# A change to a kernel

A Trainium2 kernel in raw Bass. Each change is traced through the code before it is run; then its result is given, and at the end why.

## The inputs

From the reference program:

~~~python
D_MODEL = 1024
BATCH = 1
SEQ = 512
DEPTH = 1
DEC_BATCH = 8
DEC_SEQ = 16
PAST_LEN = 512
CHUNK = 64
Q_BLOCK = 128
HEAD_DIM = 64
A_HEADS = 8
A_KV_HEADS = 2
A_REP = A_HEADS // A_KV_HEADS
IDX_HEADS = 4
IDX_DIM = 64
TOPK_MAX = 256
B_HEADS = 8
N_BRANCH = 2
ROPE_THETA = 10000.0
N_EXPERTS = 16
N_GROUPS = 4
EXP_PER_GROUP = N_EXPERTS // N_GROUPS
TOP_K = 2
D_EXPERT = 512
RMS_EPS = 1e-6
A_WIDTH = A_HEADS * HEAD_DIM
B_WIDTH = B_HEADS * HEAD_DIM
IN_SIZES = (A_WIDTH, A_KV_HEADS * HEAD_DIM, A_KV_HEADS * HEAD_DIM, IDX_HEADS * IDX_DIM, IDX_DIM,
            IDX_HEADS, B_WIDTH, B_WIDTH, B_WIDTH, N_BRANCH * D_MODEL)
N_IN = sum(IN_SIZES)
kernel_name = "hybrid_dsa_stickbreak_moe_stream_step"
_drawn_inputs = setup_inputs
def setup_inputs(seed: int = 0) -> dict:
    key = jax.random.key(seed)
    ks = jax.random.split(key, 24)
    def nrm(k, shape, scale):
        return jax.random.normal(k, shape, jnp.float32) * scale
    return {
        "x_prompt": nrm(ks[0], (BATCH, SEQ, D_MODEL), 1.0),
        "x_sample": nrm(ks[1], (DEC_BATCH, DEC_SEQ, D_MODEL), 1.0),
        "cache_a_k": nrm(ks[2], (DEPTH, DEC_BATCH, PAST_LEN, A_KV_HEADS, HEAD_DIM), 1.0),
        "cache_a_v": nrm(ks[3], (DEPTH, DEC_BATCH, PAST_LEN, A_KV_HEADS, HEAD_DIM), 1.0),
        "cache_idx_k": nrm(ks[4], (DEPTH, DEC_BATCH, PAST_LEN, IDX_DIM), 1.0),
        "cache_b_k": nrm(ks[5], (DEPTH, DEC_BATCH, PAST_LEN, B_HEADS, HEAD_DIM), 1.0),
        "cache_b_v": nrm(ks[6], (DEPTH, DEC_BATCH, PAST_LEN, B_HEADS, HEAD_DIM), 1.0),
        "c_prompt": nrm(ks[7], (BATCH, D_MODEL), 1.0),
        "c_sample": nrm(ks[8], (DEC_BATCH, D_MODEL), 1.0),
        "norm1_g": 1.0 + nrm(ks[9], (DEPTH, D_MODEL), 0.02),
        "norm2_g": 1.0 + nrm(ks[10], (DEPTH, D_MODEL), 0.02),
        "w_ada": nrm(ks[11], (DEPTH, D_MODEL, 6 * D_MODEL), 0.5 * D_MODEL ** -0.5),
        "b_ada": nrm(ks[12], (DEPTH, 6 * D_MODEL), 0.01),
        "w_in": nrm(ks[13], (DEPTH, D_MODEL, N_IN), D_MODEL ** -0.5),
        "qn_g": 1.0 + nrm(ks[14], (DEPTH, HEAD_DIM), 0.02),
        "kn_g": 1.0 + nrm(ks[15], (DEPTH, HEAD_DIM), 0.02),
        "w_branch_a": nrm(ks[16], (DEPTH, A_WIDTH, D_MODEL), A_WIDTH ** -0.5),
        "w_branch_b": nrm(ks[17], (DEPTH, B_WIDTH, D_MODEL), B_WIDTH ** -0.5),
        "w_out": nrm(ks[18], (DEPTH, D_MODEL, D_MODEL), D_MODEL ** -0.5),
        "w_router": nrm(ks[19], (D_MODEL, N_EXPERTS), D_MODEL ** -0.5),
        "b_router": nrm(ks[20], (N_EXPERTS,), 0.01),
        "w_exp_gate": nrm(ks[21], (DEPTH, N_EXPERTS, D_MODEL, D_EXPERT), D_MODEL ** -0.5),
        "w_exp_up": nrm(ks[22], (DEPTH, N_EXPERTS, D_MODEL, D_EXPERT), D_MODEL ** -0.5),
        "w_exp_down": nrm(ks[23], (DEPTH, N_EXPERTS, D_EXPERT, D_MODEL), D_EXPERT ** -0.5),
    }
def setup_inputs(seed=0):
    import zlib
    import numpy as np
    out = dict(_drawn_inputs(seed))
    spreads = {}
    factors = {'norm1_g': 2.948, 'qn_g': 8.0, 'kn_g': 3.014}
    for name, (base, spread) in spreads.items():
        noise = np.random.default_rng([zlib.crc32(name.encode()), seed]).standard_normal(out[name].shape)
        drawn = base * np.exp(spread * noise) if base else spread * noise
        out[name] = __import__('jax').numpy.asarray(drawn.astype(out[name].dtype))
    for name, factor in factors.items():
        out[name] = (out[name] * factor).astype(out[name].dtype)
    return out
~~~

## The kernel

This version passes the check below. Parts that the changes do not touch are left out, as marked.

~~~python
from contextlib import ExitStack
import numpy as np
import concourse.bass as bass
from concourse import mybir
F32 = mybir.dt.float32
BF16 = mybir.dt.bfloat16
I32 = mybir.dt.int32
U32 = mybir.dt.uint32
ALU = mybir.AluOpType
ACT = mybir.ActivationFunctionType
X = mybir.AxisListType.X
P = 128
# ... lines 13 to 15 left out
DEC_B, DEC_S, PAST = 8, 16, 512
NT = SEQ // P + DEC_B * DEC_S // P
TOK = NT * P
SMP = NT - 1
# ... lines 20 to 24 left out
NE, NG, EPG = 16, 4, 4
# ... lines 26 to 39 left out
UNIT = 64
UNITS = NE + 2 * TOK // UNIT
# ... lines 42 to 47 left out
O_QB = O_F + 5120
O_KB = O_QB + 2560
O_VB = O_KB + 2560
O_VA = O_VB + 2560
O_OA = O_VA + 640
# ... lines 53 to 59 stand in the diff
O_ST = O_MB + 960
O_TMP = O_ST + 180
N_TMP = 9830
MEM = O_TMP + N_TMP
def host_constants():
# ... lines 65 to 68 left out
    own = (i[:, None] // DEC_S) == (i[None, :] // DEC_S)
    own_batch = np.where(own, 0.0, OUT_OF_REACH).astype(np.float32)
    cf = np.zeros((P, NCF), np.float32)
    cf[:, 0:512] = np.concatenate([ident, neg_tri, neg_ones, own_batch], 1)
    cf[:, 512:528] = np.arange(16)
    cf[:, 528:544] = np.arange(16) // EPG
    cf[:, 544:544 + UNITS] = np.arange(UNITS)
# ... lines 76 to 83 stand in the diff
    cf[:, c + UNITS + 1 + P] = i // UNIT
    cb = np.zeros((P, NCB), np.float32)
    cb[:, 0:128] = ident
    cb[:, 128:256] = np.where(i[:, None] < i[None, :], 0.0, -BIG)
    cb[:, 256:384] = np.where((i[None, :] // CHUNK) <= (i[:, None] // CHUNK), 0.0, -BIG)
# ... lines 89 to 100 left out
    return {
        "const_f": cf,
# ... lines 103 to 105 left out
def build(nc, a, o, scratch):
    ctx = ExitStack()
    with ctx:
        def sem(name):
            return ctx.enter_context(nc.semaphore(name))
        mem = ctx.enter_context(nc.sbuf_tensor("mem", [P, MEM], F32))
        ps = ctx.enter_context(nc.psum_tensor("ps", [P, 8 * 512], F32))
        def view(at, n, pat=None, **dims):
            v = mem[:, at:at + n]
            return v if pat is None else v.rearrange(pat, **dims)
        def bview(at, n, pat=None, **dims):
            v = mem[:, at:at + n // 2].bitcast(BF16)
            return v if pat is None else v.rearrange(pat, **dims)
# ... lines 119 to 124 left out
        slab_no = {s: n for n, s in enumerate(slabs)}
# ... lines 126 to 139 left out
        assert O_QB + 2 * SLAB <= O_OA
        x1 = view(O_H, 5120, "p (t n) -> p t n", t=NT)
        ident = view(O_CF, 128)
        neg_tri = view(O_CF + 128, 128)
        neg_ones = view(O_CF + 256, 128)
        own_batch = view(O_CF + 384, 128)
        iota_e = view(O_CF + 512, 16)
        group_e = view(O_CF + 528, 16)
# ... lines 148 to 157 stand in the diff
        before_b = bview(O_CB + 192, 128)
        ones_b = bview(O_CB + 256, 128)
        pick_b = bview(O_CB + 320, 1024, "p (b n) -> p b n", b=DEC_B)
        newmask_b = bview(O_CB + 832, 1024, "p (b n) -> p b n", b=DEC_B)
        mb_at = {1: 0, 2: 128, 3: 320, 4: 576}
        mask_bias = {q: bview(O_MB + mb_at[q], P * (q + 1)) for q in (1, 2, 3)}
        mask_bias[SMP] = bview(O_MB + mb_at[4], SKEYS)
# ... lines 165 to 177 left out
        assert 3 * P + 16 + 2 * KD * NCOND <= 6 * P
        m9 = view(O_OA + 1280 + 16 * P, 12 * P, "p (i n) -> p i n", i=12)
        s9T = view(O_OA + 1280 + 28 * P, KD * 32, "p (k n) -> p k n", k=KD)
        assert 1280 + 28 * P + KD * 32 <= 5120
        ht = [view(O_TMP + 1024 * i, 1024) for i in range(2)]
        c9 = view(O_TMP + 6144, 1024)[0:NCOND]
        s9 = view(O_TMP + 7168, 1024)[0:NCOND]
        NTK = 15 * HD + IH
        tok = view(O_TMP, 5 * NTK, "p (t n) -> p t n", t=NT)
        t0 = O_TMP + 5 * NTK
# ... lines 188 to 192 left out
        score = {q: view(O_TMP + sc_at[q], P * (q + 1)) for q in (1, 2, 3)}
        score[SMP] = view(O_TMP + sc_at[4], SKEYS + SPAD)
        O_IX = O_TMP + 1152 + SKEYS + SPAD
# ... lines 196 to 198 left out
        assert O_IX + 2560 + 5120 <= MEM
        prob = [view(O_TMP + 1024 * i, 640) for i in range(2)]
        probT = [view(O_TMP + 2048 + 1024 * i, 640, "p (c q) -> p c q", q=P) for i in range(2)]
        prob_g = [view(O_TMP + 1024 * i, 1024, "p (g s) -> p g s", g=AKV) for i in range(2)]
        probT_g = [view(O_TMP + 2048 + 1024 * i, 1024, "p (g s) -> p g s", g=AKV) for i in range(2)]
        assert 4096 <= O_IX + 2560 - O_TMP
# ... lines 205 to 209 left out
        ebuf_s = [view(O_TMP + 640 * i, SKEYS) for i in range(2)]
        att_s = [view(O_TMP + 1280 + 640 * i, SKEYS) for i in range(2)]
        esum = [view(O_TMP + 6144 + 384 * i, 384) for i in range(2)]
        zrows = [view(O_TMP + 2560 + SKEYS * i, SKEYS) for i in range(2)]
        ob_rows = [view(O_TMP + 6912 + P * i, P) for i in range(2)]
        kcT = [view(O_F + 2048 * i, 2048, "p (j s) -> p j s", j=NPAIR) for i in range(2)]
        qb_bd = view(O_F + 4096, 1024, "p (b j c) -> p b j c", b=DEC_B, j=NPAIR)
        g1 = {False: view(O_TMP, 1024), True: view(O_TMP + 1024, 1024)}
        bc2 = {False: view(O_TMP + 2048, 2048), True: view(O_TMP + 4096, 2048)}
        g2 = {False: view(O_TMP + 2048, 1024), True: view(O_TMP + 3072, 1024)}
        gated = [view(O_TMP + 6144 + 512 * i, 512) for i in range(2)]
        sg = [[view(O_TMP + 7168 + 640 * i + 320 * j, 320) for j in range(2)] for i in range(2)]
        gb = [[view(O_TMP + 8448 + 640 * i + 320 * j, 320) for j in range(2)] for i in range(2)]
        h2 = [view(O_TMP + 7168 + 1024 * i, 1024) for i in range(2)]
# ... lines 224 to 226 left out
        rt = O_TMP + 4096
        R3 = {}
        for n, name in enumerate("lg aff bi ing bm oh1 oh2 pr sb t1 t2".split()):
# ... lines 230 to 233 left out
        for n, name in enumerate("p q r s m1 u v m2".split()):
# ... lines 235 to 242 left out
        gidx = view(rt, 5); eidx = view(rt + 5, 10, "p (t i) -> p t i", t=NT)
        rmx = view(rt + 15, 5); rsm = view(rt + 20, 5); rrc = view(rt + 25, 5)
        aw = [view(rt + 30 + 5 * i, 5) for i in range(2)]
        den = view(rt + 40, 5); rden = view(rt + 45, 5)
# ... lines 247 to 255 stand in the diff
        sel_b = bview(rt + 290, 80, "p (t e) -> p t e", t=NT)
        found = view(rt + 330, 2 * NT * UNITS, "p (c j) -> p c j", j=UNITS)
        over = view(rt + 330, NE * 9, "p (e k) -> p e k", k=9)
        assert rt + 330 + 2 * NT * UNITS <= O_TMP + 7168
        ids = view(st, 2 * (UNITS + TOK // UNIT + 2), "p (j a) -> p j a", a=2).bitcast(U32)
# ... lines 261 to 263 left out
        unit_w = view(st + 130, UNITS + TOK // UNIT)
        assert 130 + UNITS + TOK // UNIT <= 180
        mw_at = [SLAB * (slab_no[("bra",)] % NSLAB), SLAB * (slab_no[("brb",)] % NSLAB), O_QB, O_QB + SLAB,
                 SLAB * (slab_no[("wo", 0)] % NSLAB), SLAB * (slab_no[("wo", 1)] % NSLAB), O_F, O_QB + 2 * SLAB, O_TMP + N_TMP - SLAB]
        assert O_QB + 3 * SLAB <= 33792 and rt + 330 <= O_TMP + N_TMP - SLAB
        mw = [view(i, SLAB) for i in mw_at]
        hx = view(O_TMP, HALF)
        hxT = view(O_TMP + 512, HALF, "p (c r) -> p c r", r=P)
        sil = [view(O_TMP + 1024 + 128 * i, 128) for i in range(2)]
        hid = [view(O_TMP + 1280 + 128 * i, 128) for i in range(2)]
        hidT = [view(O_TMP + 1536 + 128 * i, 128) for i in range(2)]
        yj = view(33792, HALF)
        ysum = [view(1024 * t, 1024) for t in range(NT)]
        zeros = view(O_TMP + 8470, 1024)
# ... lines 278 to 288 left out
        def out_rows(name, t):
            p_, s_ = rows2[name]
            return s_[0:P, :] if t == SMP else p_[P * t:P * (t + 1), :]
        def by_k(w, c, n, k=KD):
            return w[:, c:c + n].rearrange("(k p) n -> p k n", k=k)
        def slab_moves(s, n):
# ... lines 295 to 318 left out
            return [(v[:, w], a[n_][0, s[1]].rearrange("(c p) h d -> p c (h d)", p=P))
                    for w, n_ in enumerate(("cache_b_k", "cache_b_v"))]
        slab_ld = [sem(f"slab_loaded{i}") for i in range(NSLAB)]
        slab_used = sem("slab_used")
        landed, total = [], [0] * NSLAB
        for n, s in enumerate(slabs):
# ... lines 325 to 327 left out
        def plan(key, slot, own_signal=False):
            place[key] = (slot, used[slot])
            used[slot] += 1
            if not own_signal:
                used_full[slot] += 1
                nfull[key] = used_full[slot]
# ... lines 334 to 397 left out
        for j in range(NPAIR):
            plan(("bO", j), 6 + j % 2, own_signal=True)
        marks["a"] = list(used)
        for b in range(DEC_B):
            plan(("kaT", b), b)
        for u in range(NA + 3):
            if u < NA:
                plan(("L", u), (0, 2)[u % 2])
            if 2 <= u < NA + 2:
                plan(("T", u - 2), 4)
            if u >= 3 and (u - 3 == 0 or a_group(u - 3) != a_group(u - 4)):
                plan(("O", a_group(u - 3)), 6 + a_group(u - 3) % 2, own_signal=True)
        marks["b_sample"] = list(used)
        for i in range(NU, NB):
            for j in range(NPAIR):
                plan(("kcT", i, j), 2 if j % 2 == 0 else 5)
            plan(("bO", 4 + i - NU), 6 + i % 2, own_signal=True)
        marks["m"] = list(used)
        for i in range(16):
            for j in range(4):
                plan(("mg", i, j), 4 * (i % 2) + j)
        marks["o"] = list(used)
        for t in range(NT):
            for n in range(2):
                plan(("wo", t, n), (2 * t + n) % 4)
        for t in range(NT):
            for h in range(2):
                plan(("h2T", t, h), 4 + h)
            plan(("lg", t), 6)
# ... lines 427 to 432 stand in the diff
        def may_fill(key):
            s, k = place[key]
            if k:
                nc.tensor.wait_ge(free[s], k)
            return bank(s)
        def filled(key, ins):
            ins.then_inc(full[place[key][0]], 1)
        def result(eng, key):
            eng.wait_ge(full[place[key][0]], nfull[key])
            return bank(place[key][0])
# ... lines 443 to 446 left out
        (c_ld, cb_ld, c9_ld, rows_ld, m9_st0, m9_st1, rot_ld, rows_st, kb_st0, kb_st1, bc2_ld,
         x1_ld,  h2_st0, h2_st1, g2_ld, entries_ready, out_st,
         ro_st0, ro_st1) = (
            sem(n) for n in "c_ld cb_ld c9_ld rows_ld m9_st0 m9_st1 rot_ld rows_st kb_st0 kb_st1 bc2_ld "
                            "x1_ld h2_st0 h2_st1 g2_ld entries_ready out_st "
                            "ro_st0 ro_st1".split())
# ... lines 453 to 455 left out
        act_did, dve_did, pool_did = sem("act_did"), sem("dve_did"), sem("pool_did")
        (rows_zero, m9_first, modT_ready, hT_act, hT_dve) = (
            sem(n) for n in "rows_zero m9_first modT_ready hT_act hT_dve".split())
        (s9_ready, s9T_ready, m9_raw, m9_ready, h_sums, h_ready, sq_ready, ss10_ready,
         rms10_ready, ro_ready, qibd_ready, relu_used, kbt_ready, vb_ready, mask_ready) = (
            sem(n) for n in "s9_ready s9T_ready m9_raw m9_ready h_sums h_ready sq_ready ss10_ready "
                            "rms10_ready ro_ready qibd_ready relu_used "
                            " kbt_ready vb_ready mask_ready".split())
        (qabd_ready, nmax_ready, exp_ready, prob_ready, pT_act, pT_dve, av_done) = (
            sem(n) for n in " qabd_ready nmax_ready exp_ready prob_ready pT_act pT_dve av_done".split())
        (qbbd_ready, z_full, l_ready, sp_ready, cum_full, att_ready, kcT_act, kcT_dve, bv_done, ob_ready, ob_full,
         zq_full, zq_ready) = (
            sem(n) for n in "qbbd_ready z_full l_ready sp_ready cum_full att_ready kcT_act kcT_dve bv_done ob_ready "
                            "ob_full zq_full zq_ready".split())
        (sg_ready, gb_ready, merged, merge_read, x1_ready, sum2_ready, h2_ready, h2T_ready, e_in, e_out,
# ... lines 471 to 476 stand in the diff
        wr_ld, brb_ld = sem("wr_ld"), sem("brb_ld")
        idx_in_ready, idx_out_ready, hx_ld, x_full, hxT_ready = (
            sem(n) for n in "idx_in_ready idx_out_ready hx_ld x_full hxT_ready".split())
        gate_full, up_full, sil_done, hid_done, hT_full, hidT_done = (
            [sem(f"{n}{i}") for i in range(2)] for n in "gate_full up_full sil_done hid_done hT_full hidT_done".split())
        down_full, yj_ready, y_st = (sem(n) for n in "down_full yj_ready y_st".split())
        held = {e: sem(f"held_{e}") for e in ("act", "dve", "pe", "pool")}
        zeros_ready, zeros_st, y_all = sem("zeros_ready"), sem("zeros_st"), sem("y_all")
        tile_ld = [sem(f"tile_loaded{t}") for t in range(NT)]
# ... lines 486 to 491 left out
            def settle(self):
                self.eng.wait_ge(self.s, self.n)
        def two_banks(sl):
            return ps[:, 512 * sl:512 * sl + 1024].rearrange("p (g n) -> p g n", g=2)
        def bcast(v, shape, axis):
            return v.unsqueeze(axis).broadcast_to(shape)
        def bo_group(i):
            return i // SMP if i < NU else 4 + i - NU
        def pair_block(i):
            return i // SMP, SMP - 1 - i % SMP
# ... lines 502 to 515 left out
        def _(sp):
            sp.dma_start(c9[0:1, :], a["c_prompt"]).then_inc(c9_ld, 16)
            sp.dma_start(c9[1:NCOND, :], a["c_sample"]).then_inc(c9_ld, 16)
            sp.dma_start(view(O_CF, NCF), a["const_f"]).then_inc(c_ld, 16)
            for n_, at in (("b_ada", 0), ("norm1_g", 48), ("norm2_g", 56)):
                row = a[n_].rearrange("a (r n) -> (a r) n", n=P)
                sp.dma_start(rows_t[at:at + row.shape[0]], row).then_inc(rows_ld, 16)
            sp.wait_ge(rows_zero, 1)
            for i, n_ in enumerate(("qn_g", "kn_g")):
                sp.dma_start(rows_t[64 + i:65 + i, 0:HD], a[n_]).then_inc(rows_ld, 16)
            for t in range(NT):
                sp.dma_start(xt[:, t, :], xs if t == SMP else xp[P * t:P * t + P, :]).then_inc(tile_ld[t], 16)
            for n, s in enumerate(slabs):
                if n >= NSLAB:
                    sp.wait_ge(slab_used, n - NSLAB + 1)
                for dst, src in slab_moves(s, n):
                    sp.dma_start(dst, src).then_inc(slab_ld[n % NSLAB], 16)
                if n == NSLAB:
                    sp.dma_start(view(O_CB, NCB // 2), a["const_b"]).then_inc(cb_ld, 16)
                if s == ("brb",):
                    sp.wait_ge(bv_done, NB)
                    sp.wait_ge(rows_st, 160)
                    for g in range(2):
                        sp.dma_start(gx[g], by_k(w_in, COL["gl"] + D * g + 512, 512)).then_inc(gx_ld[g], 16)
            def expert_part(e, w):
                k = 3 * (e % 3) + w
                src = a[("w_exp_gate", "w_exp_up", "w_exp_down")[w]][0, e].rearrange("(k p) n -> p k n", p=P)
                sp.dma_start(mw[k].rearrange("p (k n) -> p k n", k=4 if w == 2 else KD), src).then_inc(w_ld[k], 16)
            sp.wait_ge(merge_read, 1)
# ... lines 545 to 547 left out
            sp.wait_ge(wo_done, 1)
            expert_part(1, 1)
            expert_part(1, 2)
            expert_part(2, 0)
            sp.wait_ge(e_in, 1)
            expert_part(2, 1)
            sp.wait_ge(slots_ready, 1)
# ... lines 555 to 560 stand in the diff
                    sp.wait_ge(part_used, e - 2)
                    expert_part(e, w)
# ... lines 563 to 572 stand in the diff
            g = nc.gpsimd
            pool.dma_start(rot, a["rotary"]).then_inc(rot_ld, 16)
            def second_scale(i):
                m = m9[:, i, :]
                pool.wait_ge(m9_raw, i - 7)
                own(g.tensor_scalar(m, m, 1.0, None, ALU.add))
                own.settle()
                g.tensor_tensor(m, m, g9[:, i - 8, :], ALU.mult).then_inc(m9_ready, 1)
            g.memset(zeros, 0.0).then_inc(zeros_ready, 1)
            for t in range(NT):
# ... lines 583 to 589 left out
                pool.dma_start(out_rows("ak", t), rs_[:, 512:640]).then_inc(ro_st[t % 2], 16)
                pool.dma_start(out_rows("ix", t), rs_[:, 896:960]).then_inc(ro_st[t % 2], 16)
                pool.dma_start(out_rows("av", t), va[:, t, :]).then_inc(rows_st, 16)
            for t in range(NT):
                pool.wait_ge(vb_ready, t + 1)
                pool.dma_start(out_rows("bv", t), vb[:, t, :]).then_inc(rows_st, 16)
            ada_rows(pool, 4, 4, m9_st[1])
            second_scale(8)
            for t in range(NT):
                pool.wait_ge(kbt_ready, t + 1)
                pool.dma_start(out_rows("bk", t), kbt[t % 2]).then_inc(kb_st[t % 2], 16)
# ... lines 601 to 607 left out
            for i in range(16):
                m, h = i // 2, i % 2
                pool.wait_ge(gb_ready, i + 1)
                g.tensor_tensor(mergedT[:, m, 320 * h:320 * h + 320], gb[i % 2][0], gb[i % 2][1],
                                ALU.add).then_inc(merged, 1)
            pool.wait_ge(merge_read, 1)
            pool.dma_start(x1[:, 0:SMP, :], xp.rearrange("(t p) n -> p t n", p=P)).then_inc(x1_ld, 16)
            pool.dma_start(x1[:, SMP, :], xs).then_inc(x1_ld, 16)
            pool.dma_start(brb, a["b_router"].unsqueeze(0).broadcast_to([P, NE])).then_inc(y_st, 16)
            pool.dma_start(wr, a["w_router"].rearrange("(k p) n -> p k n", k=KD)).then_inc(wr_ld, 16)
# ... lines 618 to 623 stand in the diff
            pool.wait_ge(h2_st[0], 48)
            pool.wait_ge(h2_st[1], 32)
            def hold(sm, v):
                pool.wait_ge(sm, v)
                pool.sem_inc(held["pool"], 1)
            def gather(u, n):
                g.tensor_copy(idx_in, ids[:, u, 0:1].rearrange("p j a -> p (j a)")).then_inc(idx_in_ready, 1)
# ... lines 631 to 637 left out
            for e in range(NE):
                n = g.value_load(unit_n[0:1, e:e + 1], min_val=1, max_val=TOK // UNIT)
                at = g.value_load(unit_0[0:1, e:e + 1], min_val=0, max_val=UNITS - 1)
                with pool.Fori(0, n) as i:
                    u = at + i
                    hold(x_full, u + 2)
                    gather(bass.ds(u + 2, 1), u + 3)
                    hold(yj_ready, u + 1)
                    g.tensor_copy(idx_out, ids[:, bass.ds(u, 1), 1:2].rearrange("p j a -> p (j a)")).then_inc(idx_out_ready, 1)
                    hold(idx_out_ready, u + 1)
                    pool.indirect_dma_start(y_halves, bass.IndirectOffsetOnAxis(ap=idx_out, axis=0), yj, None,
                                            compute_op=ALU.add).then_inc(y_st, 16)
# ... lines 650 to 655 stand in the diff
            pool.wait_ge(kb_st[0], 48)
            pool.wait_ge(kb_st[1], 32)
        @block.scalar
        def _(act):
            own = Own(act, act_did)
# ... lines 661 to 664 left out
            def copy_out(key, dst, src=None, scale=1.0):
                r = result(act, key)
                ins = s.activation(dst, r if src is None else src, ACT.Copy, scale=scale)
# ... lines 668 to 671 left out
            def ada(i):
                r = result(act, ("ada", i))
                own(s.activation(m9[:, i, :], r[:, 0:P], ACT.Copy))
# ... lines 675 to 682 left out
            for t in range(NT):
                r = result(act, ("h1T", t, 0))
                read(("h1T", t, 0), s.activation(hT[:, 0:4, P * t:P * t + P],
                                                 r.rearrange("p (k q) -> p k q", k=4), ACT.Copy))
# ... lines 687 to 697 left out
            for t in range(NT):
                r = result(act, ("qa", t))
                read(("qa", t), s.activation(tok[:, t, 0:512], r, ACT.Copy))
            for t in range(NT):
                r = result(act, ("kvq", t))
                own(s.activation(tok[:, t, 512:640], r[:, 0:128], ACT.Copy))
                own(s.activation(va[:, t, :], r[:, 128:256], ACT.Copy))
                read(("kvq", t), s.activation(tok[:, t, 640:896], r[:, 256:512], ACT.Copy))
            ada(4)
            ada(5)
            for t in range(NT):
                r = result(act, ("kiwi", t))
                was_read(act, ("kvq", t))
                read(("kiwi", t), s.activation(tok[:, t, 896:964], r[:, 0:68], ACT.Copy))
# ... lines 712 to 718 left out
            def turned(key):
                if key in TURN_AFTER:
                    t = TURN_AFTER[key]
                    for h in range(2):
                        r = result(act, ("roT", t, h))
                        read(("roT", t, h), s.activation(featT[:, 4 * h:4 * h + 4, P * t:P * t + P],
                                                         r.rearrange("p (k q) -> p k q", k=4), ACT.Copy))
# ... lines 726 to 808 left out
            for i in range(NA + 2):
# ... lines 810 to 827 left out
                if i >= 2 and i % 2 == 0:
# ... lines 829 to 834 left out
                    if u < NP_A:
                        own(s.activation(probT_g[u % 2][:, :, 0:w], two_banks(sl)[:, :, 0:w], ACT.Copy))
                    else:
                        own(s.activation(probT[u % 2].rearrange("p c q -> p (c q)")[:, 0:w],
                                         ps[:, 512 * sl:512 * sl + w], ACT.Copy))
# ... lines 840 to 842 left out
            def b_keys(i):
                for j in (0, 2):
                    r = result(act, ("kcT", i, j))
                    own(s.activation(kcT[i % 2][:, j, :], r, ACT.Copy))
# ... lines 847 to 869 left out
            for t in range(NT + 1):
                if t < NT:
                    act.wait_ge(x1_ready, t + 1)
                    own(s.activation(sq_junk, x1[:, t, :], ACT.Square, accum_out=ssum2[:, t:t + 1]))
                    own.settle()
                    s.activation(rstd2[:, t:t + 1], ssum2[:, t:t + 1], ACT.Sqrt, scale=1.0 / D, bias=eps).then_inc(sum2_ready, 1)
                if t >= 1:
# ... lines 877 to 879 left out
                    for h in range(2):
                        r = result(act, ("h2T", u, h))
                        own(s.activation(h2T[u % 2][:, 4 * h:4 * h + 4, :], r.rearrange("p (k q) -> p k q", k=4), ACT.Copy))
                        own.settle()
                        act.sem_inc(free[place[("h2T", u, h)][0]], 1)
                    act.sem_inc(h2T_ready, 1)
# ... lines 886 to 891 stand in the diff
            for e in range(NE):
                if e == 0:
                    act.wait_ge(jobs_ready, 1)
                n = s.value_load(unit_n[0:1, e:e + 1], min_val=1, max_val=TOK // UNIT)
                at = s.value_load(unit_0[0:1, e:e + 1], min_val=0, max_val=UNITS - 1)
                with act.Fori(0, n) as i:
                    u = at + i
# ... lines 899 to 903 left out
                    s.activation(yj, bank(7), ACT.Copy, scale=unit_w[:, bass.ds(u, 1)]).then_inc(yj_ready, 1)
# ... lines 905 to 907 left out
        def _(dve):
            own = Own(dve, dve_did)
            v = nc.vector
            def step(ins):
                own(ins)
                own.settle()
# ... lines 914 to 923 left out
            own(v.tensor_scalar(gains[:, 0:AH, :], bcast(r[:, P:P + HD], [P, AH, HD], 1), HD ** -0.5, None, ALU.mult))
            own(v.tensor_copy(gains[:, AH:AH + AKV, :], bcast(r[:, P + HD:2 * P], [P, AKV, HD], 1)))
# ... lines 926 to 929 left out
            step(v.reciprocal(rstd, rstd))
            for t in range(NT + 1):
                if t < NT:
                    if t >= 2:
                        result(dve, ("h1T", t - 2, 1))
                    v.tensor_scalar(ht[t % 2], xt[:, t, :], rstd[:, t:t + 1], None, ALU.mult).then_inc(h_ready, 1)
# ... lines 936 to 938 left out
            for half in range(2):
# ... lines 940 to 942 left out
                own(v.scalar_tensor_tensor(modT[:, 1, ks, :], r[:, 1, :, 0:NCOND], 1.0, bcast(norm1T[:, ks], [P, 4, NCOND], 2),
                                           ALU.add, ALU.mult))
# ... lines 945 to 950 left out
                wide = [P, 4, DEC_B, DEC_S]
                step(v.tensor_tensor(hs, hs, bcast(modT[:, 1, ks, 1:NCOND], wide, 3), ALU.mult))
                v.tensor_tensor(hs, hs, bcast(modT[:, 0, ks, 1:NCOND], wide, 3), ALU.add).then_inc(hT_dve, 1)
                for k in (4 * half + 2, 4 * half + 3):
                    v.tensor_scalar(hT[:, k, 0:SEQ], hT[:, k, 0:SEQ], modT[:, 1, k, 0:1], modT[:, 0, k, 0:1], ALU.mult,
                                    ALU.add).then_inc(hT_dve, 1)
            dve.wait_ge(rot_ld, 16)
            for t in range(NT):
                dve.wait_ge(sq_ready, t + 1)
                v.tensor_reduce(ss10[:, t, :], sqb.rearrange("p (h d) -> p h d", d=HD), X, ALU.add).then_inc(ss10_ready, 1)
# ... lines 961 to 1021 left out
            for i in range(NU + 2):
                if i < NU:
# ... lines 1024 to 1027 left out
                    ins = v.scalar_tensor_tensor(e[:, :, 0:w], zpair(i)[:, :, 0:w], 0.0, e[:, :, 0:w], ALU.max, ALU.add)
                    later = e[:, :, P * q:P * q + P]
                    for c in range(q - 2, -1, -1):
                        step(ins)
                        dst = esum_p[i % 2][:, :, P * c:P * c + P]
                        ins = v.tensor_tensor(dst, e[:, :, P * (c + 1):P * (c + 2)], later, ALU.add)
# ... lines 1034 to 1139 left out
            def softplus_sums(i):
# ... lines 1141 to 1145 left out
                for c in range(NC_KEYS - 2, -1, -1):
                    dst = esum[i % 2][:, P * c:P * c + P]
                    ins = v.tensor_tensor(dst, e[:, P * (c + 1):P * (c + 2)], later, ALU.add)
# ... lines 1149 to 1176 left out
            def residual(t):
                for n in range(2):
# ... lines 1179 to 1183 left out
                    step(v.tensor_tensor(xh, xh, gated[n], ALU.add))
                dve.sem_inc(x1_ready, 1)
            def second_norm(t):
                m = bc2[t == SMP]
# ... lines 1188 to 1190 left out
                step(v.reciprocal(rstd2[:, t:t + 1], rstd2[:, t:t + 1]))
# ... lines 1192 to 1194 left out
                for n in range(2):
                    c = slice(512 * n, 512 * n + 512)
                    step(v.scalar_tensor_tensor(h2[t % 2][:, c], x1[:, t, c], rstd2[:, t:t + 1], m[:, 1024 + 512 * n:1536 + 512 * n],
                                                ALU.mult, ALU.mult))
                    v.tensor_tensor(h2[t % 2][:, c], h2[t % 2][:, c], m[:, c], ALU.add).then_inc(h2_ready, 1)
# ... lines 1200 to 1209 left out
            lg, aff, bi, ing, bm, oh1, oh2, pr, sb, t1, t2 = (R3[k] for k in "lg aff bi ing bm oh1 oh2 pr sb t1 t2".split())
            full3 = [P, NT, NE]
            step(v.tensor_reduce(rmx, lg, X, ALU.max))
            own(v.tensor_tensor(lg, lg, bcast(rmx, full3, 2), ALU.subtract))
            own.settle()
            dve.sem_inc(e_in, 1)
            dve.wait_ge(e_out, 100)
            step(v.tensor_reduce(rsm, aff, X, ALU.add))
            step(v.reciprocal(rrc, rsm))
            step(v.tensor_tensor(aff, aff, bcast(rrc, full3, 2), ALU.mult))
            dve.wait_ge(y_st, 16)
            step(v.tensor_tensor(bi, aff, bcast(brb, full3, 1), ALU.add))
# ... lines 1222 to 1231 left out
            step(v.tensor_tensor(gpad[:, :, 0:NG], R4["m1"], R4["m2"], ALU.add))
# ... lines 1233 to 1239 left out
            step(v.tensor_tensor(ing, bcast(group_e, full3, 1), bcast(gidx, full3, 2), ALU.is_equal))
            own(v.tensor_scalar(t1, ing, -1.0, BIG, ALU.add, ALU.mult))
            step(v.tensor_tensor(bm, bi, ing, ALU.mult))
            step(v.tensor_tensor(bm, bm, t1, ALU.add))
# ... lines 1244 to 1248 left out
            own.settle()
            step(v.tensor_copy(eidx, i8b[:, :, 0:2]))
            own(v.tensor_tensor(oh1, bcast(iota_e, full3, 1), bcast(eidx[:, :, 0], full3, 2), ALU.is_equal))
            step(v.tensor_tensor(oh2, bcast(iota_e, full3, 1), bcast(eidx[:, :, 1], full3, 2), ALU.is_equal))
# ... lines 1253 to 1265 stand in the diff
            step(v.tensor_copy(cnt, r[:, 0:NE]))
            wide = [P, NE, 9]
            step(v.tensor_tensor(over, bcast(job_end[:, 0:9], wide, 1), bcast(cnt, wide, 2), ALU.is_lt))
            step(v.tensor_reduce(nt, over, X, ALU.add))
            step(v.tensor_scalar(nt, nt, 1.0, None, ALU.add))
            njobs = nt
            step(v.tensor_tensor_scan(ends[0], njobs, njobs, 0.0, ALU.add, ALU.max))
            end = ends[0]
            step(v.tensor_tensor(base, end, njobs, ALU.subtract))
# ... lines 1275 to 1278 left out
            step(v.tensor_scalar(base, base, float(UNIT), None, ALU.mult))
            r = result(dve, "pre")
            step(v.tensor_tensor(sb, r[:, 0:NT * NE].rearrange("p (t e) -> p t e", t=NT), bcast(base, full3, 1), ALU.add))
            for i, oh in enumerate((oh1, oh2)):
                step(v.tensor_tensor(t2, sb, oh, ALU.mult))
                step(v.tensor_reduce(slotf[:, :, i], t2, X, ALU.add))
            entries, wide = slotf.rearrange("p t i -> p (t i)"), [P, 2 * NT, UNITS]
            step(v.tensor_copy(entry_slot, entries))
# ... lines 1287 to 1306 stand in the diff
            def turn_x():
                v.tensor_copy(hxT, bank(0).rearrange("p (c r) -> p c r", c=4)).then_inc(hxT_ready, 1)
            dve.wait_ge(x_full, 1)
            turn_x()
            for e in range(NE):
                n = v.value_load(unit_n[0:1, e:e + 1], min_val=1, max_val=TOK // UNIT)
                at = v.value_load(unit_0[0:1, e:e + 1], min_val=0, max_val=UNITS - 1)
                with dve.Fori(0, n) as i:
                    u = at + i
                    for c in range(2):
                        hold(sil_done[c], u + 1)
                        hold(up_full[c], u + 1)
                        v.tensor_tensor(hid[c], sil[c], bank(2 + 2 * c, 128), ALU.mult).then_inc(hid_done[c], 1)
                        hold(hT_full[c], u + 1)
                        v.tensor_copy(hidT[c], bank(5)[:, P * c:P * c + P]).then_inc(hidT_done[c], 1)
                    hold(x_full, u + 2)
                    turn_x()
                dve.sem_inc(up_used, 1)
# ... lines 1325 to 1332 stand in the diff
            def slab_wait(s):
                n = slab_no[s]
                pe.wait_ge(slab_ld[n % NSLAB], landed[n])
                return n % NSLAB
            def slot_counts(mark):
                for s_, k_ in enumerate(marks[mark]):
                    if k_:
                        pe.wait_ge(free[s_], k_)
            def turn4(dst, blocks):
                for k, b in enumerate(blocks):
# ... lines 1343 to 1346 left out
            b = may_fill("s9T")
            for k in range(KD):
                last = tr(b[:, NCOND * k:NCOND * (k + 1)], s9[:, P * k:P * (k + 1)], ident[0:NCOND, 0:NCOND])
            filled("s9T", last)
            pe.wait_ge(s9T_ready, 1)
            pe.wait_ge(rows_ld, 80)
            b = may_fill("rows")
            tr(b[:, 0:P], rows_t, ident)
            for i in range(2):
                mm(b[:, P + HD * i:P + HD * i + HD], bcast(ident[:, 64 + i], [P, P], 1), rows_t[:, 0:HD], start=True, stop=True,
                   skip_group_check=True)
                for j in range(4):
                    r_ = 56 + 4 * i + j
                    last = mm(b[32 * j:32 * j + 32, P * (2 + i):P * (3 + i)], bcast(ident[:, r_], [P, 32], 1), rows_t,
                              start=True, stop=True, skip_group_check=True)
            filled("rows", last)
            def ada(i, used=1):
                n = slab_wait(("ada", i))
                b = may_fill(("ada", i))
                for k in range(KD + 1):
                    for j in range(4):
                        w, x_ = ((s9T[:, k, :], slab_k[n][:, k, P * j:P * j + P]) if k < KD else
                                 (bcast(ident[:, 4 * i + j], [P, 32], 1), rows_t))
                        last = mm(b[32 * j:32 * j + 32, 0:P], w, x_, start=(k == 0), stop=(k == KD), skip_group_check=True)
                filled(("ada", i), last)
# ... lines 1372 to 1374 left out
            def turn_mod(half):
                b = may_fill(("modT", half))
# ... lines 1377 to 1379 left out
                filled(("modT", half), last)
            for t in range(NT):
                pe.wait_ge(h_ready, t + 1)
                for h in range(2):
                    b = may_fill(("h1T", t, h))
                    filled(("h1T", t, h), turn4(b, [ht[t % 2][:, P * k:P * k + P] for k in range(4 * h, 4 * h + 4)]))
            def rows(name, w=512, after=None):
                n = slab_wait(("in", name))
                for t in range(NT):
                    b = may_fill((name, t))
                    for k in range(KD):
                        last = mm(b[:, 0:w], hT[:, k, P * t:P * t + P], slab_k[n][:, k, 0:w], start=(k == 0), stop=(k == KD - 1))
                    filled((name, t), last)
# ... lines 1393 to 1681 left out
            def gates(i):
                m, h = i // 2, i % 2
                for j in range(2):
# ... lines 1685 to 1689 left out
                    b = may_fill(("mg", i, j))
                    for k in range(KD):
                        last = mm(b[:, 0:320], w[:, k, P * (m % 4):P * (m % 4) + P], hT[:, k, 320 * h:320 * h + 320],
                                  start=(k == 0), stop=(k == KD - 1))
                    filled(("mg", i, j), last)
            def branches(i):
                m, h = i // 2, i % 2
                for j, (s_, rows_of) in enumerate(((("bra",), oaT), (("brb",), obT))):
                    if i == 0:
                        slab_wait(s_)
                    b = may_fill(("mg", i, 2 + j))
                    for k in range(4):
                        last = mm(b[:, 0:320], slab_4[slab_no[s_] % NSLAB][:, k, P * m:P * m + P],
                                  rows_of[:, k, 320 * h:320 * h + 320], start=(k == 0), stop=(k == 3))
                    filled(("mg", i, 2 + j), last)
# ... lines 1705 to 1717 left out
            def turn_h2(t):
                for h in range(2):
                    pe.wait_ge(h2_ready, 2 * t + h + 1)
                    b = may_fill(("h2T", t, h))
                    filled(("h2T", t, h), turn4(b, [h2[t % 2][:, P * k:P * k + P] for k in range(4 * h, 4 * h + 4)]))
            def router_logits(t):
                pe.wait_ge(h2T_ready, t + 1)
                b = may_fill(("lg", t))
                for k in range(KD):
                    last = mm(b[:, 0:NE], h2T[t % 2][:, k, :], wr[:, k, :], start=(k == 0), stop=(k == KD - 1))
                filled(("lg", t), last)
            for t in range(NT + 1):
                for n_, sn in enumerate((n0, n1)):
                    if t < NT:
                        b = may_fill(("wo", t, n_))
                        for k in range(KD):
                            last = mm(b, mergedT[:, k, P * t:P * t + P], slab_k[sn][:, k, :], start=(k == 0), stop=(k == KD - 1))
                        filled(("wo", t, n_), last)
# ... lines 1736 to 1745 left out
            b = may_fill("pre")
            mm(b[:, 0:NT * NE], before_b, sel_b, start=True, stop=False, skip_group_check=True)
            for t in range(NT - 1):
                k = NT - 1 - t
                last = mm(b[:, NE * (t + 1):NT * NE].rearrange("p (t e) -> p t e", e=NE), ones_b,
                          bcast(sel_b[:, t, :], [P, k, NE], 1), start=False, stop=(t == NT - 2), skip_group_check=True)
            filled("pre", last)
            b = may_fill("cnt")
            for t in range(NT):
                last = mm(b[:, 0:NE], ones_b, sel_b[:, t, :], start=(t == 0), stop=(t == NT - 1))
            filled("cnt", last)
# ... lines 1757 to 1765 stand in the diff
                pe.wait_ge(sm, val)
                pe.sem_inc(held["pe"], 1)
            def turn_x():
                turn4(bank(0), [hx[:, P * c:P * c + P] for c in range(4)]).then_inc(x_full, 1)
            def project(w, b, c, done):
                for k in range(KD):
                    x_ = hxT[:, k % 4, UNIT * (k // 4):UNIT * (k // 4) + UNIT]
                    for h in range(2):
                        last = mm(b[UNIT * h:UNIT * h + UNIT, 0:P], x_, w[:, k, 256 * h + P * c:256 * h + P * c + P],
# ... lines 1775 to 1778 left out
            def down(w, c):
                for h in range(2):
                    for n in range(2):
                        last = mm(bank(7)[UNIT * n:UNIT * n + UNIT, :], hidT[c][:, UNIT * h:UNIT * h + UNIT],
# ... lines 1783 to 1787 left out
            for e in range(NE):
                n = nc.tensor.value_load(unit_n[0:1, e:e + 1], min_val=1, max_val=TOK // UNIT)
                at = nc.tensor.value_load(unit_0[0:1, e:e + 1], min_val=0, max_val=UNITS - 1)
# ... lines 1791 to 1793 left out
                with pe.Fori(0, n) as i:
                    u = at + i
# ... lines 1796 to 1820 left out
def kernel(**inputs):
# ... lines 1822 to 1831 left out
    outs = [nc.dram_tensor(f"out_{i}", s, F32, kind="ExternalOutput").ap() for i, s in enumerate(shapes)]
# ... lines 1833 to 1837 left out
~~~

## The check

Each version is built for the chip and then run in the instruction-level simulator with its race detector on. The run must end, and the outputs must be finite and agree with the reference within bounds. A version can fail by a data race, a semaphore race, a deadlock, NaN or inf, wrong values, a read of memory that it has not written, or a refusal by the build. The simulator fills memory that was never written with NaN and refuses most reads of bytes that still belong to an earlier tile.

## Change 1, to the kernel above

~~~diff
--- before.py
+++ after.py
@@ -53,7 +53,7 @@
 O_OB = O_OA + 2560
 O_H = O_OB + 2560
 O_CF = O_H + 5120
-NCF = 5 * 128 + 16 + 16 + 2 * UNITS + 2 * NT + 4
+NCF = 5 * 128 + 16 + 16 + 2 * UNITS + 4 * NT + 4
 O_CB = O_CF + NCF
 NCB = 5 * 128 + 2 * 8 * 128
 O_MB = O_CB + NCB // 2
@@ -76,8 +76,9 @@
     cf[:, 544 + UNITS] = EPS
     c = 545 + UNITS
     token = np.repeat(np.arange(TOK).reshape(NT, P).T, 2, axis=1)
-    cf[:, c:c + 2 * NT] = 2 * token
-    c += 2 * NT
+    cf[:, c:c + 2 * NT] = 128 * (token // 64)
+    cf[:, c + 2 * NT:c + 4 * NT] = 2 * (token % 64)
+    c += 4 * NT
     cf[:, c:c + UNITS] = UNIT * (1 + np.arange(UNITS))
     cf[:, c + UNITS] = 2 * (TOK + i % UNIT)
     cf[:, c + UNITS + 1:c + UNITS + 1 + P] = np.arange(P) % UNIT
@@ -148,10 +149,11 @@
         iota_j = view(O_CF + 544, UNITS)
         eps = view(O_CF + 544 + UNITS, 1)
         at = O_CF + 545 + UNITS
-        entry_token = view(at, 2 * NT)
-        job_end, spare_row = view(at + 2 * NT, UNITS), view(at + 2 * NT + UNITS, 1)
-        iota_p = view(at + 2 * NT + UNITS + 1, P)
-        row_half = view(at + 2 * NT + UNITS + 1 + P, 1)
+        entry_part = [view(at + 2 * NT * i, 2 * NT) for i in range(2)]
+        at += 4 * NT
+        job_end, spare_row = view(at, UNITS), view(at + UNITS, 1)
+        iota_p = view(at + UNITS + 1, P)
+        row_half = view(at + UNITS + 1 + P, 1)
         ident_b = bview(O_CB, 128)
         later_b = bview(O_CB + 64, 128)
         chunk_b = bview(O_CB + 128, 128)
@@ -247,9 +249,12 @@
         ew = view(rt + 50, 10, "p (t i) -> p t i", t=NT)
         slotf = view(rt + 60, 10, "p (t i) -> p t i", t=NT)
         entry_job, entry_pos, entry_slot = (view(rt + i, 10).bitcast(I32) for i in (70, 250, 260))
-        at_pos = view(O_TMP, 10 * P, "p (c q) -> p c q", q=P)
-        in_job = view(O_TMP + 7168, 10 * 3 * UNITS, "p (c a j) -> p c a j", a=3, j=UNITS)
-        dest = view(O_TMP + 1280, UNITS)
+        at_pos = view(O_CB, 10 * P, "p (c q) -> p c q", q=P)
+        at_pos_b = bview(O_TMP + 7168, 10 * P, "p (c q) -> p c q", q=P)
+        in_job = bview(O_TMP + 7168 + 5 * P, 10 * 3 * UNITS, "p (c a j) -> p c a j", a=3, j=UNITS)
+        in_job_w = view(O_TMP + 7168 + 5 * P + 15 * UNITS, 10 * UNITS, "p (c j) -> p c j", j=UNITS)
+        assert 7168 + 5 * P + 25 * UNITS <= N_TMP
+        dest, slot_token = view(O_TMP + 1280, UNITS), view(O_TMP + 1280 + UNITS, UNITS)
         cnt = view(rt + 80, 16); nt = view(rt + 96, 16)
         ends = [view(rt + 128 + 16 * i, 16) for i in range(2)]; base = view(rt + 160, 16)
         brb = view(st, 16)
@@ -427,6 +432,7 @@
         plan("pre", 7)
         plan("cnt", 0)
         plan("slots", 1)
+        plan("slot_w", 2)
         marks["e"] = list(used)
         full = [sem(f"psum_full{i}") for i in range(8)]
         free = [sem(f"psum_free{i}") for i in range(8)]
@@ -471,6 +477,8 @@
          sel_ready, jobs_ready, slots_ready, wo_done) = (
             sem(n) for n in "sg_ready gb_ready merged merge_read x1_ready sum2_ready h2_ready h2T_ready e_in "
                             "e_out sel_ready jobs_ready slots_ready wo_done".split())
+        weights_ready, at_pos_ready, unit_w_ready = (sem(n) for n in "weights_ready at_pos_ready unit_w_ready".split())
+        x1_st = sem("x1_st")
         gx_ld = [sem(f"gate_half_loaded{g}") for g in range(2)]
         w_ld = [sem(f"expert_part_loaded{i}") for i in range(9)]
         gate_used, up_used, down_used = sem("gate_used"), sem("up_used"), sem("down_used")
@@ -555,6 +563,7 @@
             sp.wait_ge(h2_st[0], 48)
             sp.wait_ge(h2_st[1], 32)
             sp.wait_ge(hx_ld, 16)
+            sp.wait_ge(unit_w_ready, 1)
             expert_part(2, 2)
             for e in range(3, NE):
                 for w, part_used in enumerate((gate_used, up_used, down_used)):
@@ -563,10 +572,6 @@
             sp.wait_ge(y_all, 1)
             for t in range(NT):
                 sp.dma_start(ysum[t], yd[P * t:P * t + P, :]).then_inc(tile_ld[t], 16)
-            for t in range(NT):
-                sp.wait_ge(e_out, 100 + t + 1)
-                sp.dma_start(out_rows("y", t), ysum[t]).then_inc(out_st, 16)
-            sp.wait_ge(out_st, 16 * NT)
         @block.gpsimd
         def _(pool):
             own = Own(pool, pool_did)
@@ -618,6 +623,7 @@
             for t in range(NT):
                 pool.wait_ge(h2_ready, 2 * t + 2)
                 pool.dma_start(h2d[P * t:P * t + P, :], h2[t % 2]).then_inc(h2_st[t % 2], 16)
+                pool.dma_start(out_rows("y", t), x1[:, t, :]).then_inc(x1_st, 16)
             pool.wait_ge(h2_ready, 2 * NT)
             spread(pool, g2, 5120, 1024, g2_ld)
             pool.wait_ge(slots_ready, 1)
@@ -650,6 +656,11 @@
             hold(y_st, (at + n) * 16 + 16)
             hold(hx_ld, (at + n) * 16 + 32)
             pool.sem_inc(y_all, 1)
+            pool.wait_ge(x1_st, 16 * NT)
+            for t in range(NT):
+                pool.wait_ge(e_out, 100 + t + 1)
+                pool.dma_start(out_rows("y", t), ysum[t], accum_op=ALU.add).then_inc(out_st, 16)
+            pool.wait_ge(out_st, 16 * NT)
             pool.wait_ge(rows_st, 160)
             pool.wait_ge(ro_st[0], 96)
             pool.wait_ge(ro_st[1], 64)
@@ -886,6 +897,9 @@
             load_exp_and_ln()
             act.wait_ge(e_in, 1)
             s.activation(R3["aff"], R3["lg"], ACT.Exp).then_inc(e_out, 100)
+            act.wait_ge(entries_ready, 1)
+            s.activation(at_pos, at_pos_b, ACT.Copy).then_inc(at_pos_ready, 1)
+            act.wait_ge(unit_w_ready, 1)
             def hold(sm, val):
                 act.wait_ge(sm, val)
                 act.sem_inc(held["act"], 1)
@@ -1253,13 +1267,6 @@
             own(v.tensor_tensor(sel_b, oh1, oh2, ALU.add))
             own.settle()
             dve.sem_inc(sel_ready, 1)
-            for i, oh in enumerate((oh1, oh2)):
-                step(v.tensor_tensor(t2, aff, oh, ALU.mult))
-                step(v.tensor_reduce(aw[i], t2, X, ALU.add))
-            step(v.tensor_tensor(den, aw[0], aw[1], ALU.add))
-            step(v.reciprocal(rden, den))
-            for i in range(2):
-                own(v.tensor_tensor(ew[:, :, i], aw[i], rden, ALU.mult))
             dve.wait_ge(h2_st[0], 48)
             dve.wait_ge(h2_st[1], 32)
             r = result(dve, "cnt")
@@ -1287,20 +1294,34 @@
             own(v.tensor_scalar(entry_job, entry_slot, UNIT.bit_length() - 1, None, ALU.logical_shift_right))
             step(v.tensor_scalar(entry_pos, entry_slot, UNIT - 1, None, ALU.bitwise_and))
             step(v.tensor_tensor(in_job[:, :, 2, :], bcast(iota_j, wide, 1), bcast(entry_job, wide, 2), ALU.is_equal))
-            own(v.tensor_tensor(in_job[:, :, 0, :], in_job[:, :, 2, :], bcast(entry_token, wide, 2), ALU.mult))
-            own(v.tensor_tensor(in_job[:, :, 1, :], in_job[:, :, 2, :], bcast(ew.rearrange("p t i -> p (t i)"), wide, 2), ALU.mult))
-            own(v.tensor_tensor(at_pos, bcast(iota_p, [P, 2 * NT, P], 1), bcast(entry_pos, [P, 2 * NT, P], 2), ALU.is_equal))
+            for i in range(2):
+                own(v.tensor_tensor(in_job[:, :, i, :], in_job[:, :, 2, :], bcast(entry_part[i], wide, 2), ALU.mult))
+            own(v.tensor_tensor(at_pos_b, bcast(iota_p, [P, 2 * NT, P], 1), bcast(entry_pos, [P, 2 * NT, P], 2), ALU.is_equal))
             own.settle()
             dve.sem_inc(entries_ready, 1)
             r = result(dve, "slots")[:, 0:3 * UNITS].rearrange("p (a j) -> p a j", a=3)
             own(v.memset(ids[:, UNITS:UNITS + 2, :], 0))
-            own(v.tensor_copy(unit_w[:, 0:UNITS], r[:, 1, :]))
-            own(v.tensor_scalar(ids[:, 0:UNITS, 0], r[:, 0, :], row_half, None, ALU.add))
+            step(v.tensor_copy(slot_token, r[:, 0, :]))
+            step(v.tensor_tensor(slot_token, slot_token, r[:, 1, :], ALU.add))
+            own(v.tensor_scalar(ids[:, 0:UNITS, 0], slot_token, row_half, None, ALU.add))
             own(v.tensor_scalar(dest, r[:, 2, :], -1.0, None, ALU.add))
             own.settle()
-            step(v.scalar_tensor_tensor(dest, dest, spare_row, r[:, 0, :], ALU.mult, ALU.subtract))
+            step(v.scalar_tensor_tensor(dest, dest, spare_row, slot_token, ALU.mult, ALU.subtract))
             step(v.tensor_scalar(ids[:, 0:UNITS, 1], dest, -1.0, row_half, ALU.mult, ALU.add))
             dve.sem_inc(slots_ready, 1)
+            for i, oh in enumerate((oh1, oh2)):
+                step(v.tensor_tensor(t2, aff, oh, ALU.mult))
+                step(v.tensor_reduce(aw[i], t2, X, ALU.add))
+            step(v.tensor_tensor(den, aw[0], aw[1], ALU.add))
+            step(v.reciprocal(rden, den))
+            for i in range(2):
+                own(v.tensor_tensor(ew[:, :, i], aw[i], rden, ALU.mult))
+            own.settle()
+            own(v.tensor_tensor(in_job_w, in_job[:, :, 2, :], bcast(ew.rearrange("p t i -> p (t i)"), wide, 2), ALU.mult))
+            own.settle()
+            dve.sem_inc(weights_ready, 1)
+            r = result(dve, "slot_w")
+            v.tensor_copy(unit_w[:, 0:UNITS], r[:, 0:UNITS]).then_inc(unit_w_ready, 1)
             def hold(sm, val):
                 dve.wait_ge(sm, val)
                 dve.sem_inc(held["dve"], 1)
@@ -1325,8 +1346,7 @@
             for t in range(NT):
                 dve.wait_ge(tile_ld[t], 32)
                 c = ysum[t]
-                step(v.tensor_tensor(c, c, g2[t == SMP], ALU.mult))
-                v.tensor_tensor(c, c, x1[:, t, :], ALU.add).then_inc(e_out, 1)
+                v.tensor_tensor(c, c, g2[t == SMP], ALU.mult).then_inc(e_out, 1)
         @block.tensor
         def _(pe):
             mm, tr = nc.tensor.matmul, nc.tensor.transpose
@@ -1757,9 +1777,15 @@
             pe.wait_ge(entries_ready, 1)
             b = may_fill("slots")
             for c in range(2 * NT):
-                last = mm(b[:, 0:3 * UNITS], at_pos[:, c, :], in_job[:, c].rearrange("p a j -> p (a j)"),
+                last = mm(b[:, 0:3 * UNITS], at_pos_b[:, c, :], in_job[:, c].rearrange("p a j -> p (a j)"),
                           start=(c == 0), stop=(c == 2 * NT - 1))
             filled("slots", last)
+            pe.wait_ge(weights_ready, 1)
+            pe.wait_ge(at_pos_ready, 1)
+            b = may_fill("slot_w")
+            for c in range(2 * NT):
+                last = mm(b[:, 0:UNITS], at_pos[:, c, :], in_job_w[:, c], start=(c == 0), stop=(c == 2 * NT - 1))
+            filled("slot_w", last)
             pe.wait_ge(slots_ready, 1)
             pe.wait_ge(jobs_ready, 1)
             def hold(sm, val):
~~~

### Trace

1. The hunks, in order.
- `NCF` grows by `2 * NT` = 10 words, to 768; `O_CB` and everything above moves up 10.
- Host constants: `2 * token` is split into `128 * (token // 64)` and `2 * (token % 64)`.
- Views: `entry_part[0..1]` replace `entry_token`; `job_end`, `spare_row`, `iota_p`, `row_half` shift.
- `at_pos` (fp32, 1280 words) moves to `O_CB`; new `at_pos_b` (bf16), `in_job` now bf16, new `in_job_w`, `slot_token`.
- `plan("slot_w", 2)`: one more use of bank 2.
- New semaphores `weights_ready`, `at_pos_ready`, `unit_w_ready`, `x1_st`.
- SP waits for `unit_w_ready` before `expert_part(2, 2)`; its output stores and their waits on `e_out` and `out_st` leave.
- Pool stores `x1[:, t, :]` to the `y` rows, and at the end adds `ysum[t]` with `accum_op`.
- ACT copies `at_pos_b` to `at_pos`.
- DVE: the `ew` block moves after `slots_ready`; new `slot_token` sum, `in_job_w`, `unit_w` from "slot_w"; the final `+ x1` leaves.
- PE: "slots" uses bf16 operands; new "slot_w" group.

2. Constants. UNITS = 16 + 1280/64 = 36, NT = 5. Host: c starts at 581, becomes 601; `job_end` 601..637, spare 637, `iota_p` 638..766, `row_half` at `c + UNITS + 1 + P` = 766. The views give the same offsets, and 767 ≤ 768. Exact in bf16? `128 * (token // 64)` is 128 × 0..9, `2 * (token % 64)` is even and at most 126; both fit 8 significant bits. Each slot has at most one matching entry, so `r[:, 0, :] + r[:, 1, :]` equals the former `2 * token`.

3. Layout in words from `O_TMP`. `at_pos_b` 7168..7808, `in_job` 7808..8348 (1080 bf16), `in_job_w` 8348..8708; the assert reads 8708 ≤ 9830. `h2[0]` is 7168..8192, `h2[1]` 8192..9216. Can DVE overwrite `h2` while it is being stored? `dve.wait_ge(h2_st[0], 48)` and `dve.wait_ge(h2_st[1], 32)` precede all three writes: t = 0, 2, 4 give 48, t = 1, 3 give 32, and the new `x1` store uses its own semaphore. `mw[8]` begins at 9830 − SLAB, over these bytes; `expert_part(2, 2)` (k = 8) now follows `sp.wait_ge(unit_w_ready, 1)`, which follows the "slot_w" matmuls, the last readers.

4. `slot_token` is 1316..1352, `dest` 1280..1316, both inside `hid[0]` (1280..1408). `hid[0]` is written by DVE later in the unit loop, after the settled steps that read them. The area formerly belonged to `g1[True]` (1024..2048), as `dest` does; its printed-side use ends with the residuals, earlier on DVE. `slot_token` is written by `step(v.tensor_copy(slot_token, r[:, 0, :]))` before its first read, and the add takes one PSUM input only, which is legal.

5. `at_pos` at `O_CB`..+1280. NCB = 640 + 2048 = 2688, so the constants take 1344 words; the copy stays inside them and destroys `ident_b`, `later_b`, `chunk_b`, `before_b`, `ones_b`, `pick_b` and most of `newmask_b`. Who still reads these? The last printed readers are "pre" (`before_b`, `ones_b`) and "cnt" (`ones_b`). DVE takes `result(dve, "cnt")` and `result(dve, "pre")` before `dve.sem_inc(entries_ready, 1)`, and ACT's copy follows `act.wait_ge(entries_ready, 1)`. The printed unit-loop lines use none of these constants; the body of `turn4` and lines 1796 to 1820 are left out. The copy's read of `at_pos_b` is concurrent only with PE's read.

6. Bank 2, "slot_w". `may_fill` waits on `free[2]` for every earlier use; the latest is `("wo", 3, 0)`, (6 + 0) % 4 = 2, whose release line is left out. `marks["e"]` now counts the new use although nothing raises `free[2]` for it; a `slot_counts("e")` call would hang, but no printed line makes it, and "slots" on bank 1 likewise has no printed release. The group has `start=(c == 0)`, fp32 × fp32, 36 columns. Next writer: the unit loop, where DVE reads `bank(2 + 2 * c, 128)`. Is the unit_w copy ordered before PE refills bank 2? The copy's completion raises `unit_w_ready`; `act.wait_ge(unit_w_ready, 1)` precedes ACT's whole loop. On DVE the copy precedes `turn_x()`, whose `hxT_ready` the projections need because they read `hxT`; the Trainium skill, "PSUM — Partial Sum Buffer", states that the VectorE queue is strict FIFO. PE's own wait line is left out, so this closes only through that chain.

7. Cycles. PE waits `weights_ready`, `at_pos_ready`, then `slots_ready`. DVE raises `slots_ready`, then `weights_ready`, needing only "slots", which PE fills first. ACT raises `at_pos_ready` after `entries_ready`. DVE then waits `full[2]`, which PE raises. SP's `sp.wait_ge(hx_ld, 16)` depends on Pool's gather after `slots_ready`. All of these point forward.

8. The moved `ew` block. Reads `aff`, `oh1`, `oh2`, all written earlier and untouched by printed lines between; `t2` was last read by a settled reduce. `aw` rt+30..40, `ew` rt+50..60, clear of `entry_job` at rt+70. Does a load land on the routing area after `slots_ready`? `g2` is 2048..4096, below rt; `hx` is at 0, HALF words, with `hxT` at 512. `mw[8]` waits as in step 3. `own.settle()` separates `ew` from `in_job_w`, and `in_job_w` from `weights_ready`.

9. The `x1` store. Trip t follows `pool.wait_ge(h2_ready, 2 * t + 2)`; those increments come from `second_norm(t)`, which needs `rstd2` from ACT, itself after `x1_ready` ≥ t + 1, so `x1[:, t, :]` is final. Does anything overwrite `x1` (at `O_H`) while the DMA reads? The passing version read `x1` at the very end, so it survived there; `mw[7]` ends at or below 33792 and `yj` starts at 33792. Whether these lie below `O_H` cannot be formed from printed constants, but a write over `x1` would have corrupted the former final add.

10. The accumulating stores. The Trainium skill, "DMA: Bandwidth & Descriptors", makes accumulate a GpSimd feature and requires the earlier DMA's semaphore to be awaited. `pool.wait_ge(x1_st, 16 * NT)` = 80 is the full count of five DMAs, so no partial count meets it. `e_out` is 100 after the Exp, then 101 (t = 0), 103 (t = 2), 105 (t = 4), each from the multiply's completion. Row ranges are disjoint, and `pool.wait_ge(out_st, 16 * NT)` replaces SP's removed wait. `y_all` is raised before these waits, so SP's `ysum` loads proceed. Value: x1 + ysum × g2, as before.

11. Legality and space. `in_job` slices start at even bf16 offsets; bf16 × bf16 matmul into fp32 PSUM; ACT casts bf16 to fp32 within SBUF. Growth is 40 bytes per partition; the total cannot be formed.

12. Weighing. No printed line shows a certain fault. The riskiest new accesses are ACT's write of `at_pos` over the constants, closed by `act.wait_ge(entries_ready, 1)`, and the refill of bank 2, closed only through `hxT_ready`. A race in the unprinted lines is the remaining possibility. The version is expected to pass.

Verdict before the run: it passes the check (chance of passing: 70 in 100).

### Result

The version passed the check. It also gave the right result on a Trainium2 chip.

## Why change 1 passed

A near version failed with a data race:

~~~text
RaceCondition: Single-core race (core 0)
READ(mem) without proper synchronization with prior op WRITE(mem) which is DVE instruction #665, but this READ is only synchronized with DVE instructions through #664.
Prior Instruction I-5095 : DVE TensorTensor wait:S[dve_did]>=587 out=[dt.float32@mem_set+48702:[[53146, 128], [2, 5]]] in=[dt.float32@mem_set+48682:[[53146, 128], [1, 5]], dt.float32@mem_set+48697:[[53146, 128], [1, 5]]] op=AluOpType.mult  update:S[dve_did]++1
[cut]
~~~

From that version to this one:

~~~diff
--- before.py
+++ after.py
@@ -1317,4 +1317,5 @@
             for i in range(2):
                 own(v.tensor_tensor(ew[:, :, i], aw[i], rden, ALU.mult))
+            own.settle()
             own(v.tensor_tensor(in_job_w, in_job[:, :, 2, :], bcast(ew.rearrange("p t i -> p (t i)"), wide, 2), ALU.mult))
             own.settle()
~~~

The change held because every moved or new access sits behind a wait on its writer. The weakest place was the moved `ew` block on DVE. The two `own(v.tensor_tensor(ew[:, :, i], aw[i], rden, ALU.mult))` writes are not followed by a settle of their own, and the next instruction, the new `in_job_w` multiply, reads both columns of `ew`. The `own.settle()` between them makes DVE wait on `dve_did` for both writes.

The near version lacked that line. The message names the writer: I-5095, a DVE mult with output pattern `[2, 5]` at 48702. Its inputs are at 48682 and 48697; with `aw[1]` at rt+35 and `rden` at rt+45 in a layout ten apart they would differ by 10, but they differ by 15, which fits `aw[0]` (rt+30) and `rden` (rt+45), and the output is 20 above the first input, `ew[:, :, 0]` at rt+50. The reader's line is cut; it is likely the `in_job_w` multiply.

The rule comes from the Trainium skill, "VectorE: DVE Perf Modes": a read-after-write between two consecutive DVE ops without a wait or an explicit drain between them is not safe and can read stale data, as measured on trn2. The message agrees. Before the change these writes stood earlier, and many settled `step(...)` calls lay between them and the reader.

The trace in hindsight. Step 8 decided it: "`own.settle()` separates `ew` from `in_job_w`" names the line whose absence raced in the near version. Step 12 ranked the `at_pos` write and the bank 2 refill as riskier than that spot. Step 6 rested on left-out lines (the release of `free[2]`, any `slot_counts("e")` call, PE's wait on `hxT_ready`), step 5 on the unprinted unit loop, step 9 on the former final add instead of addresses. The passing check settles these for the simulator: no hang, no race on bank 2, the constants or `x1`. The chip run gave the right result as well.

To carry over. When a block of DVE writes is moved next to its reader, check that a wait on the last write still stands between them; the settles that happened to lie in between at the old place do not move with it.
